# Decoder layer with gated convolutions, layer norms and spatially gated feed-forward

A Trainium2 kernel in Tile, and a series of changes to it. Each change is traced through the code, then its result is given.

The kernel keeps 520 token columns (512 prompt, 8 sample) on the free axis and channels on partitions, and splits both operands of its weight products into a high and a low F32R part, so that each such product is three TensorE matmuls into PSUM. ScalarE and VectorE evacuate PSUM, run the gates, convolutions and norms, and write the next operands into tagged slots (`X`, `Y`, `R`, `T`, `B`, `W`). Most weight units stream in through `need`, which loads jobs ahead of use, and some pairs of units go through `Seven`, a seven-product block scheme that is advanced by `stop` between the matmuls of other units. The v units are transposed, measured with `bn_stats` and spilled to DRAM; `v_finish` turns the statistics into `mv`, `rs` and `nmr` and also writes `rowsum` and `mixs`, and `fetch` and `mix_unit` use these later. All semaphores come from the order in which the code issues accesses to each tile.

## The inputs

The reference program's inputs, by name, type and shape:

~~~text
x_prompt: float32 [1, 512, 1024]
x_sample: float32 [8, 1, 1024]
cache_conv_a: float32 [1, 8, 30, 1024]
cache_conv_b: float32 [1, 8, 2, 1024]
w_in_ab: float32 [1, 1024, 7168]
conv_a_w: float32 [1, 31, 1024]
conv_a_b: float32 [1, 1024]
norm_a_g: float32 [1, 1024]
norm_a_b: float32 [1, 1024]
conv_b_w: float32 [1, 3, 1024]
w_out_ab: float32 [1, 2048, 1024]
w_in_c: float32 [1, 1024, 6144]
w_s_c: float32 [1, 8, 128, 128]
b_s_c: float32 [1, 8, 128]
norm_v_g: float32 [1, 2048]
norm_v_b: float32 [1, 2048]
w_out_c: float32 [1, 2048, 1024]
ln_g: float32 [2, 1024]
ln_b: float32 [2, 1024]
~~~

## The kernel

This version passes the check below.

~~~python
import math
from contextlib import ExitStack
import concourse.bass as bass
import concourse.tile as tile
from concourse import mybir
from concourse._compat import with_exitstack
from concourse.masks import make_identity
F32 = mybir.dt.float32
F32R = mybir.dt.float32r
BF16 = mybir.dt.bfloat16
AF = mybir.ActivationFunctionType
ALU = mybir.AluOpType
AX = mybir.AxisListType
P = 128
D = 1024
E2 = 2048
SEQ = 512
NS = 8
T = SEQ + NS
TH = T // 2
KT = 8
WA = 31
WB = 3
PADA = WA - 1
PADB = WB - 1
NH = 8
NC = 4
ALPHA = 4.0 ** 0.25
EPS = 1e-5
PA_W = 0
PA_B = 31
PA_G = 32
PA_BB = 33
PB_W = 34
LN0_G, LN0_B, LN1_G, LN1_B = 37, 38, 39, 40
NPA = 41
WSLOTS = 12
NRAW = 4
AHEAD = 10
VPAIRS = (7, 10, 13)
FORMS_AT = (2, 3, 4, 5)
V_FINISH = 1
def _plan(text):
    return [(t[0], *map(int, t[1:])) for t in text.split()]
PLAN = (
    _plan("u01 u2 g01 g2 u34 u5 g34 g5 u67 g6 g7"),
    _plan("u01 u2 g01 g2 u34 u5 g34 g5 u67 g6 g7"),
)
CUT = 260
NWARM = 28
DVE_BIAS = (5, 7)
@with_exitstack
def decoder_kernel(
    ctx: ExitStack,
    tc: tile.TileContext,
    xT: bass.AP,
    w0: bass.AP,
    wu: bass.AP,
    cache_a: bass.AP,
    cache_b: bass.AP,
    pa_in: bass.AP,
    pv_in: bass.AP,
    wsT_in: bass.AP,
    bs_in: bass.AP,
    ws00_in: bass.AP,
    y_out: bass.AP,
    cap_out: bass.AP,
    cas_out: bass.AP,
    cbp_out: bass.AP,
    cbs_out: bass.AP,
    vs_out: bass.AP,
):
    nc = tc.nc
    const = ctx.enter_context(tc.tile_pool(name="const", bufs=1))
    slots = ctx.enter_context(tc.tile_pool(name="slots", bufs=1))
    wpool = ctx.enter_context(tc.tile_pool(name="wpool", bufs=1))
    tpool = ctx.enter_context(tc.tile_pool(name="tpool", bufs=1))
    tiny = ctx.enter_context(tc.tile_pool(name="tiny", bufs=1))
    cps = ctx.enter_context(tc.tile_pool(name="cps", bufs=2, space=bass.MemoryType.PSUM))
    zps = ctx.enter_context(tc.tile_pool(name="zps", bufs=2, space=bass.MemoryType.PSUM))
    mps = ctx.enter_context(tc.tile_pool(name="mps", bufs=2, space=bass.MemoryType.PSUM))
    spill = ctx.enter_context(tc.tile_pool(name="spill", bufs=1, space=bass.MemoryType.DRAM))
    def xs_slot(dt, name):
        return slots.tile([P, T], dt, tag="X", name=name, bufs=16)
    def y_slot(dt, name, n=T):
        return slots.tile([P, n], dt, tag="Y", name=name, bufs=17)
    def r_slot(name, dt=F32, shape=(P, T)):
        return slots.tile(list(shape), dt, tag="R", name=name, bufs=16)
    def tmp(name):
        return tpool.tile([P, T], F32, tag="T", name=name, bufs=7)
    def btmp(name):
        return tpool.tile([P, T], F32, tag="B", name=name, bufs=4)
    def zt(name):
        return zps.tile([P, 2, 512], F32, tag="z", name=name)
    def mt(name):
        return mps.tile([P, 512], F32, tag="m", name=name)
    def zh(z):
        return z[:, :, :TH]
    def two(t):
        return t.rearrange("p (a b) -> p a b", a=2)
    def hs(h):
        return slice(h * TH, (h + 1) * TH)
    def w_slot(name, shape=(P, KT, P), tag="W"):
        return wpool.tile(list(shape), F32R, tag=tag, name=name, bufs={"W": WSLOTS, "M": 3, "raw": NRAW}[tag])
    def load_raw(n):
        raw = wpool.tile([P, KT, P], F32, tag="raw", name=f"raw_{n}", bufs=NRAW)
        nc.sync.dma_start(raw, wu[n - 2])
        return raw
    class Chain:
        def __init__(self):
            self.last = None
        def add(self, make):
            if self.last is None:
                self.last = make().ins
            else:
                with tc.issue_after(self.last):
                    ins = make().ins
                self.last = ins
    casts = Chain()
    def high(out, src, n):
        if n >= 72 + min(VPAIRS, default=16):
            casts.add(lambda: nc.scalar.copy(out, src))
        else:
            nc.scalar.copy(out, src)
    def parts(n, raw, tags=("W", "W"), kind="w"):
        hi = w_slot(f"{kind}hi_{n}", tag=tags[0])
        high(hi, raw, n)
        lo = w_slot(f"{kind}lo_{n}", tag=tags[1])
        if n in BY_DMA and kind == "w":
            nc.scalar.mul(lo, raw, -1.0)
            nc.gpsimd.dma_start(lo, wu[n - 2], accum_op=ALU.add)
        else:
            nc.vector.tensor_tensor(lo, raw, hi.bitcast(F32), op=ALU.subtract)
        return hi, lo
    def load_unit(n):
        return parts(n, load_raw(n), EXTRA.get(n, ("W", "W")))
    def load_pair(n1, n2):
        r1, r2 = load_raw(n1), load_raw(n2)
        w = {}
        def part(key, src, n):
            t = w_slot(f"w{key}_{n1}", (P, 2, 4, P))
            high(t[:, 0], src, n)
            nc.vector.tensor_tensor(t[:, 1], src, t[:, 0].bitcast(F32), op=ALU.subtract)
            w[key] = lambda k: (t[:, 0, k], t[:, 1, k])
        part("a11", r1[:, :4], n1)
        nc.vector.tensor_tensor(r2[:, :4], r2[:, :4], r2[:, 4:], op=ALU.add)
        part("s1", r2[:, :4], n2)
        part("a12", r1[:, 4:], n1)
        nc.vector.tensor_tensor(r1[:, :4], r1[:, :4], r2[:, :4], op=ALU.add)
        part("s2", r1[:, :4], n1)
        part("a22", r2[:, 4:], n2)
        nc.vector.tensor_tensor(r2[:, 4:], r1[:, :4], r2[:, 4:], op=ALU.subtract)
        part("s3", r2[:, 4:], n2)
        nc.vector.tensor_tensor(r1[:, 4:], r1[:, 4:], r1[:, :4], op=ALU.add)
        part("s4", r1[:, 4:], n1)
        return w
    BY_DMA = set(range(10, 50)) | set(range(72, 78))
    EXTRA = {}
    for base in (64, 128):
        EXTRA[base + 6] = ("M", "M")
        EXTRA[base + 7] = ("M", "raw")
    JOBS = [(n,) for n in range(2, 72)]
    v = 0
    while v < 16:
        JOBS += [(72 + v, 73 + v)] if v in VPAIRS else [(72 + v,)]
        v += 2 if v in VPAIRS else 1
    def c_unit(half, tag, i):
        return 88 + 24 * half + 8 * (i // 4) + (0 if tag == "u" else 4) + i % 4
    for half in range(2):
        JOBS += [tuple(c_unit(half, tag, i) for i in ii) for tag, *ii in PLAN[half]]
        JOBS += [(88 + 24 * half + n,) for n in range(16, 24)]
    place = {job: j for j, job in enumerate(JOBS)}
    loaded = []
    def need(*job):
        j = place[job]
        ahead = lambda: sum(2 if len(q) == 1 else 7 for q in JOBS[j + 1 : len(loaded)])
        while len(loaded) < len(JOBS) and (len(loaded) <= j or ahead() < AHEAD):
            q = JOBS[len(loaded)]
            loaded.append(load_unit(*q) if len(q) == 1 else load_pair(*q))
        return loaded[j]
    def unit(n):
        return need(n)
    def mm(ps, w, ah, al, c):
        hi, lo = w
        for k in range(KT):
            for j, (a, b) in enumerate(((hi, ah), (lo, ah), (hi, al))):
                nc.tensor.matmul(
                    ps,
                    a[:, k, :],
                    b[k][:, c],
                    start=(k == 0 and j == 0),
                    stop=(k == KT - 1 and j == 2),
                )
    def halves(z):
        return [z[:, h, :] for h in range(2)]
    def mm2(z, w, ah, al, ks=range(KT)):
        hi, lo = w
        for k in ks:
            for h in range(2):
                for j, (a, b) in enumerate(((hi, ah), (lo, ah), (hi, al))):
                    nc.tensor.matmul(
                        z[h][:, :TH],
                        a[:, k, :],
                        b[k][:, hs(h)],
                        start=(k == 0 and j == 0),
                        stop=(k == KT - 1 and j == 2),
                    )
    warm = const.tile([P, P], BF16, name="warm")
    nc.vector.memset(warm, 1.0)
    wps = mt("warm")
    for j in range(NWARM):
        nc.tensor.matmul(wps[:, :P], warm, warm, start=True, stop=True)
    xh, xl = [], []
    w0h, w0l = [], []
    zg = zt("z_first")
    z0 = [[zg[:, j, :] for j in range(2)]]
    z0.append([cps.tile([P, SEQ], F32, tag="cv", name=f"z_first{j}") for j in range(2)])
    for k in range(KT):
        x = tmp(f"x_{k}")
        if k % 4 == 0:
            raw = wpool.tile([P, 4, 2, P], F32, tag="raw", name=f"raw_s{k}", bufs=NRAW)
            w0h.append(wpool.tile([P, 4, 2, P], F32R, tag="W", name=f"whi_s{k}", bufs=WSLOTS))
            w0l.append(wpool.tile([P, 4, 2, P], F32R, tag="W", name=f"wlo_s{k}", bufs=WSLOTS))
        q, j = k // 4, k % 4
        nc.sync.dma_start(raw[:, j], w0[:, k])
        cuts = 2 if k == 0 else 1
        for cut in range(cuts):
            c = slice(cut * T // cuts, (cut + 1) * T // cuts)
            nc.sync.dma_start(x[:, c], xT[:, k, c])
        h = xs_slot(F32R, f"xh_{k}")
        lo = xs_slot(F32R, f"xl_{k}")
        if k == 0:
            nc.vector.tensor_copy(w0h[q][:, j], raw[:, j])
        else:
            nc.scalar.copy(w0h[q][:, j], raw[:, j])
        nc.vector.tensor_tensor(w0l[q][:, j], raw[:, j], w0h[q][:, j].bitcast(F32), op=ALU.subtract)
        for cut in range(cuts):
            c = slice(cut * T // cuts, (cut + 1) * T // cuts)
            nc.scalar.copy(h[:, c], x[:, c])
            nc.vector.tensor_tensor(lo[:, c], x[:, c], h[:, c].bitcast(F32), op=ALU.subtract)
        xh.append(h)
        xl.append(lo)
        for m, (a, b) in enumerate(((w0h, xh), (w0l, xh), (w0h, xl))):
            for e in range(2):
                for hf in range(2):
                    nc.tensor.matmul(
                        z0[e][hf][:, :TH],
                        a[q][:, j, e, :],
                        b[k][:, hs(hf)],
                        start=(k == 0 and m == 0),
                        stop=(k == KT - 1 and m == 2),
                    )
    loaded.append(load_unit(2))
    pa = const.tile([P, KT, NPA], F32, name="pa")
    nc.sync.dma_start(pa, pa_in)
    ones_r = const.tile([P, P], F32R, name="ones_r")
    ones_d = ones_r.bitcast(F32)
    nc.gpsimd.memset(ones_d, 1.0 / D)
    ones_h = const.tile([P, P], F32, name="ones_h")
    nc.gpsimd.memset(ones_h, 2.0 / D)
    ident = const.tile([P, P], F32, name="ident")
    make_identity(nc, ident)
    eps = const.tile([P, 1], F32, name="eps")
    nc.gpsimd.memset(eps, EPS)
    neg_half = const.tile([P, NS], F32, name="neg_half")
    nc.gpsimd.memset(neg_half, -0.5)
    loaded.extend(load_unit(m) for m in range(3, 7))
    xs = []
    for j in range(2):
        t = wpool.tile([P, 4, NS, WA], F32, tag="M", name=f"xs_{j}", bufs=3)
        nc.sync.dma_start(t, cache_a[:, 4 * j : 4 * j + 4])
        xs.append(t)
    xb = tiny.tile([P, KT, NS, WB], F32, name="xb")
    nc.sync.dma_start(xb, cache_b)
    pv = const.tile([P, 2 * KT, 2], F32, name="pv")
    nc.sync.dma_start(pv, pv_in)
    ws00 = const.tile([P, NH], F32, name="ws00")
    nc.sync.dma_start(ws00, ws00_in)
    cA, sB = [], []
    apads, chs = [], []
    BG = 100000
    def one(j, name):
        if j % 2:
            return zt(name)[:, 0, :]
        return cps.tile([P, SEQ], F32, tag="cv", name=name)
    def soon():
        return tc.high_priority(3000)
    def background():
        return tc.high_priority(-BG)
    def conv_pair(pair):
        with background():
            acc = {}
            for i in pair:
                acc[i] = cps.tile([P, SEQ], F32, tag="cv", name=f"acc_{i}")
                nc.scalar.mul(acc[i], apads[i][:, 0:SEQ], pa[:, i, PA_W : PA_W + 1])
            for j in range(1, WA):
                for i in pair:
                    nc.vector.scalar_tensor_tensor(
                        acc[i],
                        apads[i][:, j : j + SEQ],
                        pa[:, i, PA_W + j : PA_W + j + 1],
                        acc[i],
                        op0=ALU.mult,
                        op1=ALU.add,
                    )
            for i in pair:
                nc.scalar.activation(
                    cA[i][:, :SEQ], acc[i], AF.Identity, bias=pa[:, i, PA_B : PA_B + 1]
                )
    n = 0
    for i in range(KT):
        if i == 0:
            z = zg
        else:
            z = zt(f"z_gate{i}")
            mm2(halves(z), unit(n), xh, xl)
        n += 1
        sg = tmp(f"sg_{i}")
        nc.scalar.activation(two(sg), zh(z), AF.Sigmoid)
        if i > 0:
            z = zt(f"z_val{i}")
            mm2(halves(z), unit(n), xh, xl)
        n += 1
        ap = y_slot(F32, f"apad_{i}", PADA + T)
        apads.append(ap)
        nc.gpsimd.memset(ap[:, :PADA], 0.0)
        if i == 0:
            for h in range(2):
                nc.vector.tensor_tensor(
                    ap[:, PADA + h * TH : PADA + (h + 1) * TH], z0[1][h][:, :TH], sg[:, hs(h)], op=ALU.mult
                )
        else:
            nc.vector.tensor_tensor(two(ap[:, PADA:]), zh(z), two(sg), op=ALU.mult)
        nc.gpsimd.tensor_copy(xs[i // 4][:, i % 4, :, PADA], ap[:, PADA + SEQ :])
        nc.gpsimd.dma_start(cap_out[:, i, :], ap[:, SEQ : SEQ + PADA])
        cA.append(r_slot(f"cA_{i}"))
        if i % 2 == 1:
            conv_pair((i - 1, i))
        z = zt(f"z_c{i}")
        mm2(halves(z), unit(n), xh, xl)
        n += 1
        c = tmp(f"c_{i}")
        nc.scalar.copy(two(c), zh(z))
        z = zt(f"z_h{i}")
        mm2(halves(z), unit(n), xh, xl)
        n += 1
        ch = y_slot(F32, f"ch_{i}", PADB + T)
        chs.append(ch)
        nc.gpsimd.memset(ch[:, :PADB], 0.0)
        nc.vector.tensor_tensor(two(ch[:, PADB:]), zh(z), two(c), op=ALU.mult)
        nc.gpsimd.tensor_copy(xb[:, i, :, PADB], ch[:, PADB + SEQ :])
        nc.gpsimd.dma_start(cbp_out[:, i, :], ch[:, SEQ : SEQ + PADB])
        s = r_slot(f"sB_{i}")
        sB.append(s)
        nc.scalar.mul(s[:, :SEQ], ch[:, 0:SEQ], pa[:, i, PB_W : PB_W + 1])
        for j in range(1, WB):
            nc.vector.scalar_tensor_tensor(
                s[:, :SEQ],
                ch[:, j : j + SEQ],
                pa[:, i, PB_W + j : PB_W + j + 1],
                s[:, :SEQ],
                op0=ALU.mult,
                op1=ALU.add,
            )
    nc.gpsimd.dma_start(cbs_out, xb)
    prodb = btmp("prodb")[:, : KT * NS * WB].rearrange("p (a b c) -> p a b c", a=KT, b=NS)
    nc.vector.tensor_tensor(
        prodb,
        xb,
        pa[:, :, None, PB_W : PB_W + WB].to_broadcast([P, KT, NS, WB]),
        op=ALU.mult,
    )
    sbs = tiny.tile([P, KT, NS], F32, name="sbs")
    nc.vector.tensor_reduce(sbs, prodb, axis=AX.X, op=ALU.add)
    for i in range(KT):
        nc.scalar.copy(sB[i][:, SEQ:], sbs[:, i, :])
    with background():
        for j in range(2):
            nc.gpsimd.dma_start(cas_out[:, 4 * j : 4 * j + 4], xs[j])
            proda = wpool.tile([P, 4, NS, WA], F32, tag="M", name=f"proda_{j}", bufs=3)
            nc.vector.tensor_tensor(
                proda,
                xs[j],
                pa[:, 4 * j : 4 * j + 4, None, PA_W : PA_W + WA].to_broadcast([P, 4, NS, WA]),
                op=ALU.mult,
            )
            cas = tiny.tile([P, 4, NS], F32, name=f"cas_{j}")
            nc.vector.tensor_reduce(cas, proda, axis=AX.X, op=ALU.add)
            for i in range(4 * j, 4 * j + 4):
                nc.scalar.activation(
                    cA[i][:, SEQ:], cas[:, i - 4 * j, :], AF.Identity, bias=pa[:, i, PA_B : PA_B + 1]
                )
    def mean_of(m, src, name):
        both = tpool.tile([P, T], F32R, tag="B", name=f"parts_{name}", bufs=4)
        nn = src.shape[-1]
        hi, lo = both[:, :nn], both[:, TH : TH + nn]
        nc.scalar.copy(hi, src)
        nc.vector.tensor_tensor(lo, src, hi.bitcast(F32), op=ALU.subtract)
        nc.tensor.matmul(m, ones_r, hi, start=True, stop=False)
        nc.tensor.matmul(m, ones_r, lo, start=False, stop=True)
    def col_stats(dst, src, func, bias=0.0):
        for h in range(2):
            m = mt("st")
            mean_of(m[:, :TH], src[:, hs(h)], f"col_{h}")
            nc.scalar.activation(dst[:, hs(h)], m[:, :TH], func, bias=bias)
    for i in range(KT):
        z = zt(f"z_post{i}")
        mm2(halves(z), unit(n), xh, xl)
        n += 1
        nc.vector.tensor_tensor(two(sB[i]), zh(z), two(sB[i]), op=ALU.mult)
    def split_y(i, g, other, tag, parts):
        h = y_slot(F32R, f"yh_{tag}{i}")
        lo = y_slot(F32R, f"yl_{tag}{i}")
        for j in range(parts):
            c = slice(j * T // parts, (j + 1) * T // parts)
            nc.vector.tensor_tensor(g[:, c], g[:, c], other[:, c], op=ALU.mult)
            nc.scalar.copy(h[:, c], g[:, c])
            nc.vector.tensor_tensor(lo[:, c], g[:, c], h[:, c].bitcast(F32), op=ALU.subtract)
        yh.append(h)
        yl.append(lo)
    def gated(br, tag):
        nonlocal n
        for i in range(KT):
            z = zt(f"z_g{tag}{i}")
            mm2(halves(z), unit(n), xh, xl)
            n += 1
            g = tmp(f"silu_{tag}{i}")
            if i == KT - 1:
                for h in range(2):
                    nc.scalar.activation(g[:, hs(h)], z[:, h, :TH], AF.Silu)
            else:
                nc.scalar.activation(two(g), zh(z), AF.Silu)
            split_y(i, g, br[i], tag, 2 if i == KT - 1 else 1)
    def norm_a():
        ssq = None
        tot = btmp("tot_a")
        nc.vector.tensor_tensor(tot, cA[0], cA[1], op=ALU.add)
        for i in range(2, KT):
            nc.vector.tensor_tensor(tot, tot, cA[i], op=ALU.add)
        mean = btmp("mean_a")
        col_stats(mean, tot, AF.Copy)
        for i in range(KT):
            nc.vector.tensor_tensor(cA[i], cA[i], mean, op=ALU.subtract)
            sq = btmp(f"sq_a{i}")
            nc.scalar.activation(sq, cA[i], AF.Square)
            if ssq is None:
                ssq = sq
            else:
                nc.vector.tensor_tensor(ssq, ssq, sq, op=ALU.add)
        rstd = btmp("rstd_a")
        col_stats(rstd, ssq, AF.Sqrt, bias=eps)
        nc.vector.reciprocal(rstd, rstd)
        for i in range(KT):
            nc.vector.tensor_tensor(cA[i], cA[i], rstd, op=ALU.mult)
            nc.scalar.activation(
                cA[i],
                cA[i],
                AF.Silu,
                scale=pa[:, i, PA_G : PA_G + 1],
                bias=pa[:, i, PA_BB : PA_BB + 1],
            )
    yh, yl = [], []
    gated(sB, "b")
    norm_a()
    res = []
    for d in range(KT):
        xr = tmp(f"xr_{d}")
        nc.sync.dma_start(xr, xT[:, d, :])
        r = r_slot(f"r_{d}")
        if d == 2:
            z = [cps.tile([P, SEQ], F32, tag="cv", name=f"z_o{d}{h}") for h in range(2)]
            mm2(z, unit(n), yh, yl)
            for h in range(2):
                nc.vector.scalar_tensor_tensor(
                    r[:, hs(h)], xr[:, hs(h)], ALPHA, z[h][:, :TH], op0=ALU.mult, op1=ALU.add
                )
        else:
            z = zt(f"z_o{d}")
            mm2(halves(z), unit(n), yh, yl)
            nc.vector.scalar_tensor_tensor(two(r), two(xr), ALPHA, zh(z), op0=ALU.mult, op1=ALU.add)
        n += 1
        res.append(r)
    yh, yl = [], []
    gated(cA, "a")
    def out_part(base, c0, c1, yh, yl, res, lnc, done, last=False, pool_sub=()):
        c = slice(c0, c1)
        nn = c1 - c0
        key = f"{base}_{c0}"
        tot = ssq = tot2 = None
        fold = KT - 1 if last else KT
        for d in range(KT):
            zb = one(d, f"z_p{key}_{d}")[:, :nn]
            mm(zb, unit(base + d), yh, yl, c)
            r = res[d][:, c]
            with soon():
                nc.vector.tensor_tensor(r, zb, r, op=ALU.add)
            if d == 1:
                tot = btmp(f"tot_{key}")[:, :nn]
                nc.vector.tensor_tensor(tot, res[0][:, c], r, op=ALU.add)
            elif d in (2, 3):
                nc.vector.tensor_tensor(tot, tot, r, op=ALU.add)
            if d < 3:
                continue
            if d == 3:
                sh = mt(f"shift_{key}")
                nc.tensor.matmul(sh[:, :nn], ones_h, tot, start=True, stop=True)
                for e in (4, 5, 0, 1, 2, 3, 6, 7):
                    nc.vector.tensor_tensor(res[e][:, c], res[e][:, c], sh[:, :nn], op=ALU.subtract)
            for e in range(4) if d == 3 else (d,):
                sq = tmp(f"sq_{key}_{e}")[:, :nn]
                nc.scalar.activation(sq, res[e][:, c], AF.Square)
                if e == 0:
                    ssq = sq
                elif e < fold:
                    nc.vector.tensor_tensor(ssq, ssq, sq, op=ALU.add)
            if d == 5:
                tot2 = btmp(f"tot2_{key}")[:, :nn]
                nc.vector.tensor_tensor(tot2, res[4][:, c], r, op=ALU.add)
            elif 5 < d < fold:
                nc.vector.tensor_tensor(tot2, tot2, r, op=ALU.add)
        def norm():
            m = mt(f"mean_{key}")
            q = mt(f"sqs_{key}")
            if last:
                nc.tensor.matmul(m[:, :nn], ones_d, tot2, start=True, stop=False)
                nc.tensor.matmul(m[:, :nn], ones_d, res[7][:, c], start=False, stop=True)
                nc.tensor.matmul(q[:, :nn], ones_d, ssq, start=True, stop=False)
                nc.tensor.matmul(q[:, :nn], ones_d, sq, start=False, stop=True)
            else:
                mean_of(m[:, :nn], tot2, f"tot_{key}")
                mean_of(q[:, :nn], ssq, f"ssq_{key}")
            msq = btmp(f"msq_{key}")[:, :nn]
            nc.scalar.activation(msq, m[:, :nn], AF.Square)
            if pool_sub:
                ms = btmp(f"ms_{key}")[:, :nn]
                nc.scalar.copy(ms, m[:, :nn])
            rstd = btmp(f"rstd_{key}")[:, :nn]
            with soon():
                nc.vector.tensor_tensor(rstd, q[:, :nn], msq, op=ALU.subtract)
                nc.scalar.activation(rstd, rstd, AF.Sqrt, bias=eps)
                nc.vector.reciprocal(rstd, rstd)
            for d in range(KT):
                r = res[d][:, c]
                if d in pool_sub:
                    nc.gpsimd.tensor_tensor(r, r, ms, op=ALU.subtract)
                else:
                    nc.vector.tensor_tensor(r, r, m[:, :nn], op=ALU.subtract)
            for d in range(KT):
                r = res[d][:, c]
                g = pa[:, d, lnc : lnc + 1]
                bias = pa[:, d, lnc + 1 : lnc + 2]
                if last:
                    if d % 4 == 0:
                        out = wpool.tile([P, 4, nn], F32, tag="raw", name=f"out_{d}", bufs=NRAW)
                    o = out[:, d % 4, :]
                    nc.vector.tensor_tensor(r, r, rstd, op=ALU.mult)
                    if d in DVE_BIAS:
                        nc.vector.tensor_scalar(o, r, g, bias, op0=ALU.mult, op1=ALU.add)
                    else:
                        nc.scalar.activation(o, r, AF.Identity, scale=g, bias=bias)
                    if d % 2 == 1:
                        e = d % 4
                        nc.sync.dma_start(y_out[:, d - 1 : d + 1, c], out[:, e - 1 : e + 1, :])
                    continue
                nc.vector.tensor_tensor(r, r, rstd, op=ALU.mult)
                nc.scalar.activation(r, r, AF.Identity, scale=g, bias=bias)
                done(d, c0, c1)
        return norm
    x1h = [None] * KT
    x1l = [None] * KT
    last_act = [None]
    def split_x1(d, c0, c1):
        c = slice(c0, c1)
        if c0 == 0:
            x1h[d] = xs_slot(F32R, f"x1h_{d}")
            x1l[d] = xs_slot(F32R, f"x1l_{d}")
        last_act[0] = nc.scalar.copy(x1h[d][:, c], res[d][:, c]).ins
        nc.vector.tensor_tensor(
            x1l[d][:, c], res[d][:, c], x1h[d][:, c].bitcast(F32), op=ALU.subtract
        )
    out_part(n, 0, TH, yh, yl, res, LN0_G, split_x1)()
    out_part(n, TH, T, yh, yl, res, LN0_G, split_x1)()
    n += KT
    NV = 2 * KT
    NVF = 6
    vt = [None] * NV
    vtok = [None] * NV
    vs = tiny.tile([P, NV, NS], F32, name="vs")
    stats = y_slot(F32, "stats", NC * NV * 6).rearrange("p (a b c) -> p a b c", a=NC, b=NV)
    def v_tok(i):
        nc.gpsimd.tensor_copy(vs[:, i, :], vt[i][:, SEQ:])
        m = mt(f"vt_{i}")
        for c in range(NC):
            nc.tensor.transpose(m[:, c * P : (c + 1) * P], vt[i][:, c * P : (c + 1) * P], ident)
        t = tmp(f"vtok_{i}")[:, :SEQ]
        nc.scalar.copy(t, m)
        for c in range(NC):
            nc.vector.bn_stats(stats[:, c, i, :], t[:, c * P : (c + 1) * P])
        vtok[i] = spill.tile([P, SEQ], F32, name=f"vd_{i}")
        nc.gpsimd.dma_start(vtok[i], t)
    xf = [[None] * 4 for _ in range(4)]
    def x_forms(k):
        b11, b12 = res[k][:, hs(0)], res[k][:, hs(1)]
        b21, b22 = res[k + 4][:, hs(0)], res[k + 4][:, hs(1)]
        full = [tmp(f"xf_{k}_{j}") for j in range(2)]
        f = [full[j // 2][:, hs(j % 2)] for j in range(4)]
        nc.vector.tensor_tensor(f[0], b11, b12, op=ALU.subtract)
        nc.vector.scalar_tensor_tensor(f[1], f[0], -1.0, b22, op0=ALU.mult, op1=ALU.subtract)
        nc.vector.tensor_tensor(f[2], b22, b12, op=ALU.subtract)
        nc.vector.scalar_tensor_tensor(f[3], f[1], -1.0, b21, op0=ALU.mult, op1=ALU.subtract)
        for j in range(2):
            hi = r_slot(f"xfh{j}_{k}", F32R)
            nc.scalar.copy(hi, full[j])
            lo = r_slot(f"xfl{j}_{k}", F32R)
            nc.vector.tensor_tensor(lo, full[j], hi.bitcast(F32), op=ALU.subtract)
            for o in range(2):
                xf[2 * j + o][k] = (hi[:, hs(o)], lo[:, hs(o)])
    def product(ps, a, b, first=False):
        for k in range(4):
            (ah, al), (bh, bl) = a(k), b(k)
            for j, (p, q) in enumerate(((ah, bh), (al, bh), (ah, bl))):
                nc.tensor.matmul(
                    ps, p, q, start=(first and k == 0 and j == 0), stop=(k == 3 and j == 2),
                    skip_group_check=True,
                )
    class Seven:
        def __init__(self, key, job, c1, c2):
            self.key, self.job, self.c1, self.c2 = key, job, c1, c2
        def x(self, half, h):
            return lambda k: (x1h[4 * half + k][:, hs(h)], x1l[4 * half + k][:, hs(h)])
        def f(self, j):
            return lambda k: xf[j - 1][k]
        def copy(self, out, src):
            with soon():
                nc.scalar.copy(out, src)
        def add(self, out, src):
            with soon():
                nc.vector.tensor_tensor(out, out, src, op=ALU.add)
        def p1(self):
            self.w = need(*self.job)
            z = zt(f"z_{self.key}")
            self.b1, self.b2 = z[:, 0, :TH], z[:, 1, :TH]
            product(self.b1, self.w["a11"], self.x(0, 0), True)
            self.copy(self.c1[:, hs(0)], self.b1)
        def p5(self):
            product(self.b2, self.w["s1"], self.f(1), True)
        def p2(self):
            b3 = cps.tile([P, SEQ], F32, tag="cv", name=f"z_{self.key}_2")[:, :TH]
            product(b3, self.w["a12"], self.x(1, 0), True)
            self.add(self.c1[:, hs(0)], b3)
        def p6(self):
            product(self.b1, self.w["s2"], self.f(2))
            self.copy(self.c1[:, hs(1)], self.b1)
        def p7(self):
            product(self.b1, self.w["s3"], self.f(3))
            self.copy(self.c2[:, hs(1)], self.b1)
            self.add(self.c2[:, hs(1)], self.b2)
        def p4(self):
            product(self.b1, self.w["a22"], self.f(4))
            self.copy(self.c2[:, hs(0)], self.b1)
        def p3(self):
            product(self.b2, self.w["s4"], self.x(1, 1))
            self.add(self.c1[:, hs(1)], self.b2)
        def steps(self):
            self.p1()
            self.p5()
            self.p2()
            self.p6()
            yield
            self.p7()
            yield
            self.p4()
            self.p3()
    for i in range(NVF):
        z = one(i, f"z_v{i}_0")[:, :TH]
        mm(z, unit(n + i), x1h, x1l, hs(0))
        vt[i] = y_slot(F32, f"v_{i}")
        with soon():
            nc.scalar.copy(vt[i][:, hs(0)], z)
    for i in range(NVF):
        z = one(i, f"z_v{i}_1")[:, :TH]
        mm(z, unit(n + i), x1h, x1l, hs(1))
        t = vt[i]
        with tc.issue_after(last_act[0]):
            nc.scalar.activation(t[:, hs(0)], t[:, hs(0)], AF.Gelu_apprx_tanh)
        nc.scalar.activation(t[:, hs(1)], z, AF.Gelu_apprx_tanh)
        if i > 0:
            v_tok(i - 1)
        if i in FORMS_AT:
            x_forms(FORMS_AT.index(i))
    wt = wpool.tile([P, NH, P], F32, tag="M", name="wt", bufs=3)
    nc.gpsimd.dma_start(wt, wsT_in)
    bs = wpool.tile([P, NH, P], F32, tag="M", name="bs", bufs=3)
    nc.gpsimd.dma_start(bs, bs_in)
    nc.gpsimd.affine_select(
        wt, wt, pattern=[[0, NH], [1, P]], compare_op=ALU.is_ge, fill=0.0, base=0, channel_multiplier=-1
    )
    wth, wtl = [], []
    for j in range(2):
        w = wt[:, 4 * j : 4 * j + 4, :].rearrange("p a b -> p (a b)")
        wth.append(y_slot(F32R, f"wth_{j}", SEQ))
        wtl.append(y_slot(F32R, f"wtl_{j}", SEQ))
        nc.gpsimd.tensor_copy(wth[j], w)
        nc.gpsimd.tensor_tensor(wtl[j], w, wth[j].bitcast(F32), op=ALU.subtract)
    flight = [iter(()), lambda: None]
    def stop(last=False):
        for _ in flight[0]:
            if not last:
                return
    waiting = [NVF - 1]
    def tok():
        if waiting:
            v_tok(waiting.pop(0))
    def v_gelu(i, src, sign=1.0):
        nc.scalar.activation(two(vt[i]), src, AF.Gelu_apprx_tanh, scale=sign)
        waiting.append(i)
    i = NVF
    while i < NV:
        pair = i in VPAIRS
        if pair:
            for j in range(2):
                vt[i + j] = y_slot(F32, f"v_{i + j}")
            flight[0] = Seven(f"v{i}", (n + i, n + i + 1), vt[i], vt[i + 1]).steps()
            stop()
            tok()
            i += 2
            if i == NV:
                break
        z = zt(f"z_v{i}")
        for j in range(2):
            mm2(halves(z), unit(n + i), x1h, x1l, range(4 * j, 4 * j + 4))
            stop(j == 1)
            tok()
        if pair:
            v_gelu(i - 2, two(vt[i - 2]))
            v_gelu(i - 1, two(vt[i - 1]), -1.0)
        vt[i] = y_slot(F32, f"v_{i}")
        v_gelu(i, zh(z))
        if i in FORMS_AT:
            x_forms(FORMS_AT.index(i))
        i += 1
    if NV - 2 in VPAIRS:
        def last_v():
            v_gelu(NV - 2, two(vt[NV - 2]))
            v_gelu(NV - 1, two(vt[NV - 1]), -1.0)
        flight[1] = last_v
    n += NV
    mv = tiny.tile([P, NC, 2], F32, name="mv")
    rs = tiny.tile([P, NC], F32, name="rs")
    nmr = tiny.tile([P, NC], F32, name="nmr")
    mixs = tiny.tile([P, NV, NS], F32, name="mixs")
    rowsum = wpool.tile([P, NH, P], F32, tag="M", name="rowsum", bufs=3)
    def v_finish():
        while waiting:
            tok()
        for c in range(NC):
            nc.vector.bn_aggr(mv[:, c, :], stats[:, c, :, :].rearrange("p a b -> p (a b)"))
        nc.vector.tensor_scalar_add(rs, mv[:, :, 1], EPS)
        nc.gpsimd.tensor_tensor(rs, rs, neg_half[:, :NC], op=ALU.pow)
        nc.vector.scalar_tensor_tensor(nmr, mv[:, :, 0], -1.0, rs, op0=ALU.mult, op1=ALU.mult)
        for j in range(2):
            m = mt(f"rows_{j}")
            nc.tensor.matmul(m, ones_r, wth[j], start=True, stop=False)
            nc.tensor.matmul(m, ones_r, wtl[j], start=False, stop=True)
            nc.scalar.mul(
                rowsum[:, 4 * j : 4 * j + 4, :].rearrange("p a b -> p (a b)"), m, float(D)
            )
        ssum = tiny.tile([P, NS], F32, name="ssum")
        nc.vector.tensor_reduce(ssum, vs.rearrange("p a b -> p b a"), axis=AX.X, op=ALU.add)
        m = mt("vs_mean")
        nc.tensor.matmul(m[:, :NS], ones_d, ssum, start=True, stop=True)
        smean = tiny.tile([P, NS], F32, name="smean")
        nc.vector.tensor_scalar_mul(smean, m[:, :NS], 0.5)
        bc = lambda t: t[:, None, :].to_broadcast([P, NV, NS])
        nc.vector.tensor_tensor(vs, vs, bc(smean), op=ALU.subtract)
        vq = mixs
        nc.vector.tensor_tensor(vq, vs, vs, op=ALU.mult)
        qsum = tiny.tile([P, NS], F32, name="qsum")
        nc.vector.tensor_reduce(qsum, vq.rearrange("p a b -> p b a"), axis=AX.X, op=ALU.add)
        m = mt("vs_var")
        nc.tensor.matmul(m[:, :NS], ones_d, qsum, start=True, stop=True)
        srs = tiny.tile([P, NS], F32, name="srs")
        nc.vector.tensor_scalar(srs, m[:, :NS], 0.5, EPS, op0=ALU.mult, op1=ALU.add)
        nc.gpsimd.tensor_tensor(srs, srs, neg_half, op=ALU.pow)
        nc.vector.tensor_tensor(vs, vs, bc(srs), op=ALU.mult)
        pb = lambda j: pv[:, :, j : j + 1].to_broadcast([P, NV, NS])
        nc.vector.tensor_tensor(vs, vs, pb(0), op=ALU.mult)
        nc.vector.tensor_tensor(vs, vs, pb(1), op=ALU.add)
        nc.gpsimd.dma_start(vs_out, vs)
        four = lambda t: t.rearrange("p (a c) b -> p a c b", c=2)
        nc.vector.tensor_tensor(
            four(mixs), four(vs), ws00[:, :, None, None].to_broadcast([P, NH, 2, NS]), op=ALU.mult
        )
        nc.vector.tensor_tensor(
            four(mixs), four(mixs), bs[:, :, None, 0:1].to_broadcast([P, NH, 2, NS]), op=ALU.add
        )
    def fetch(i):
        t = tmp(f"vback_{i}")[:, :SEQ]
        nc.sync.dma_start(t, vtok[i])
        for c in range(NC):
            b = t[:, c * P : (c + 1) * P]
            if c < 2:
                nc.vector.tensor_scalar(
                    b, b, mv[:, c, 0:1], rs[:, c : c + 1], op0=ALU.subtract, op1=ALU.mult
                )
            else:
                nc.scalar.activation(
                    b, b, AF.Identity, scale=rs[:, c : c + 1], bias=nmr[:, c : c + 1]
                )
        return t
    def mix_unit(i, back):
        h = i // 2
        cm = tpool.tile([P, P], F32, tag="cm", name=f"cm_{i}", bufs=2)
        nc.vector.scalar_tensor_tensor(
            cm, rowsum[:, h, :], pv[:, i, 1:2], bs[:, h, :], op0=ALU.mult, op1=ALU.add
        )
        m = mt(f"mix_{i}")
        for c in range(NC):
            nc.tensor.matmul(
                m[:, c * P : (c + 1) * P], back[:, c * P : (c + 1) * P], wt[:, h, :], start=True, stop=True
            )
        t = tmp(f"mix_{i}")
        nc.vector.scalar_tensor_tensor(
            t[:, :SEQ].rearrange("p (c t) -> p c t", c=NC),
            m.rearrange("p (c t) -> p c t", c=NC),
            pv[:, i, 0:1],
            cm[:, None, :].to_broadcast([P, NC, P]),
            op0=ALU.mult,
            op1=ALU.add,
        )
        nc.gpsimd.tensor_copy(t[:, SEQ:], mixs[:, i, :])
        return t
    back = {}
    def finish(i, u, g):
        nc.vector.tensor_tensor(u, u, g, op=ALU.mult)
        split_y(i, u, mix_unit(i, back[i]), "c", 1)
    funcs = Chain()
    def follow():
        then, flight[1] = flight[1], lambda: None
        then()
    us = {}
    def gated(tag, i, t):
        if tag == "u":
            us[i] = t
        else:
            finish(i, us.pop(i), t)
    def c_item(half, k):
        tag, *idx = PLAN[half][k]
        ii = [8 * half + i for i in idx]
        job = tuple(c_unit(half, tag, i) for i in idx)
        func = {"u": AF.Gelu_apprx_tanh, "g": AF.Silu}[tag]
        if tag == "g":
            back.update((i, fetch(i)) for i in ii)
        ts = [{"u": btmp, "g": tmp}[tag](f"{tag}_{i}") for i in ii]
        def ends():
            for t, sign in zip(ts, (1.0, -1.0)):
                funcs.add(lambda: nc.scalar.activation(t, t, func, scale=sign))
            for i, t in zip(ii, ts):
                gated(tag, i, t)
        if len(job) == 2:
            stop(True)
            follow()
            flight[:] = [Seven(f"{tag}{ii[0]}", job, *ts).steps(), ends]
            stop()
            return
        z = zt(f"z_{tag}{ii[0]}")
        for j in range(2):
            mm2(halves(z), unit(*job), x1h, x1l, range(4 * j, 4 * j + 4))
            stop(j == 1)
        with soon():
            last = nc.scalar.copy(two(ts[0]), zh(z)).ins
        with tc.issue_after(last):
            follow()
            ends()
    def c_half(half):
        for k in range(len(PLAN[half])):
            c_item(half, k)
            if half == 0 and k == V_FINISH:
                v_finish()
        stop(True)
        follow()
    yh, yl = [], []
    c_half(0)
    r1 = []
    for d in range(KT):
        z = zt(f"z_q{d}")
        mm2(halves(z), unit(104 + d), yh, yl)
        r = tmp(f"r1_{d}")
        nc.vector.scalar_tensor_tensor(
            two(r), two(x1h[d].bitcast(F32)), ALPHA, zh(z), op0=ALU.mult, op1=ALU.add
        )
        nc.vector.scalar_tensor_tensor(
            r, x1l[d].bitcast(F32), ALPHA, r, op0=ALU.mult, op1=ALU.add
        )
        t = spill.tile([P, T], F32, name=f"rd_{d}")
        nc.gpsimd.dma_start(t, r)
        r1.append(t)
    yh, yl = [], []
    c_half(1)
    res = []
    for d in range(KT):
        r = r_slot(f"r2_{d}")
        nc.sync.dma_start(r, r1[d])
        res.append(r)
    n = 128
    def store(d, c0, c1):
        nc.sync.dma_start(y_out[:, d, c0:c1], res[d][:, c0:c1])
    out_part(n, 0, CUT, yh, yl, res, LN1_G, store, pool_sub=range(KT))()
    out_part(n, CUT, T, yh, yl, res, LN1_G, store, last=True, pool_sub=(3, 4, 5, 6, 7))()
def _units(w, e0, e1):
    w = w[:, e0:e1]
    n = (e1 - e0) // P
    return w.reshape(KT, P, n, P).transpose(2, 1, 0, 3)
def _chan(a, n):
    a = a.reshape(a.shape[:-1] + (n, P))
    k = a.ndim
    return a.transpose((k - 1, k - 2) + tuple(range(k - 2)))
def kernel(**inputs):
    import numpy as np
    import concourse.bacc as bacc
    from concourse.bass_utils import run_bass_kernel_spmd
    a = {k: np.asarray(v) for k, v in inputs.items()}
    x = np.concatenate([a["x_prompt"][0], a["x_sample"][:, 0]], axis=0)
    xT = _chan(x, KT)
    wab, woab = a["w_in_ab"][0], a["w_out_ab"][0]
    wc, woc = a["w_in_c"][0], a["w_out_c"][0]
    val, gate = _units(wab, 0, D), _units(wab, D, 2 * D)
    post, pre = _units(wab, 2 * D, 3 * D), _units(wab, 3 * D, 4 * D)
    hh, ga, gb = _units(wab, 4 * D, 5 * D), _units(wab, 5 * D, 6 * D), _units(wab, 6 * D, 7 * D)
    first = np.stack([gate, val, pre, hh], axis=1).reshape(4 * KT, P, KT, P)
    u, v, g = _units(wc, 0, E2), _units(wc, E2, 2 * E2), _units(wc, 2 * E2, 3 * E2)
    parts = [first, post, gb, _units(woab[D:], 0, D), ga, _units(woab[:D], 0, D), v]
    for half in range(2):
        for q in range(2):
            s = slice(8 * half + 4 * q, 8 * half + 4 * q + 4)
            parts += [u[s], g[s]]
        parts.append(_units(woc[half * D : (half + 1) * D], 0, D))
    wu = np.concatenate(parts, axis=0)
    w0 = wu[:2].transpose(1, 2, 0, 3)
    ca = _chan(a["cache_conv_a"][0], KT)
    ca = np.concatenate([ca, np.zeros(ca.shape[:3] + (1,), ca.dtype)], axis=3)
    cb = _chan(a["cache_conv_b"][0], KT)
    cb = np.concatenate([cb, np.zeros(cb.shape[:3] + (1,), cb.dtype)], axis=3)
    pa = np.concatenate(
        [
            a["conv_a_w"][0],
            a["conv_a_b"],
            a["norm_a_g"],
            a["norm_a_b"],
            a["conv_b_w"][0],
            a["ln_g"][0:1],
            a["ln_b"][0:1],
            a["ln_g"][1:2],
            a["ln_b"][1:2],
        ],
        axis=0,
    )
    pa = _chan(pa, KT)
    pv = _chan(np.concatenate([a["norm_v_g"], a["norm_v_b"]], axis=0), 2 * KT)
    wsT = a["w_s_c"][0].transpose(2, 0, 1)
    bs = np.broadcast_to(a["b_s_c"][0][None], (P, NH, P))
    ws00 = np.broadcast_to(a["w_s_c"][0][:, 0, 0][None], (P, NH))
    ins = {
        "xT": xT, "w0": w0, "wu": wu[2:], "cache_a": ca, "cache_b": cb, "pa": pa, "pv": pv,
        "wsT": wsT, "bs": bs, "ws00": ws00,
    }
    outs = {
        "y": (P, KT, T),
        "cap": (P, KT, PADA),
        "cas": (P, KT, NS, WA),
        "cbp": (P, KT, PADB),
        "cbs": (P, KT, NS, WB),
        "vs": (P, 2 * KT, NS),
    }
    nc = bacc.Bacc("TRN2", target_bir_lowering=False, num_devices=1)
    arrays, args = {}, []
    for name, arr in ins.items():
        arr = np.ascontiguousarray(arr)
        arrays[f"in_{name}"] = arr
        args.append(nc.dram_tensor(f"in_{name}", arr.shape, F32, kind="ExternalInput").ap())
    for name, shape in outs.items():
        args.append(nc.dram_tensor(f"out_{name}", shape, F32, kind="ExternalOutput").ap())
    with tile.TileContext(nc, schedule_with_timeline_sim=True) as tc:
        decoder_kernel(tc, *args)
    r = run_bass_kernel_spmd(nc, [arrays], core_ids=[0]).results[0]
    y = r["out_y"].transpose(2, 1, 0).reshape(T, D)
    back = lambda t, w: t.transpose(2, 3, 1, 0).reshape(NS, w, D)
    return (
        y[None, :SEQ],
        y[SEQ:, None, :],
        r["out_cap"].transpose(2, 1, 0).reshape(1, 1, PADA, D),
        back(r["out_cas"], WA)[None, :, 1:],
        r["out_cbp"].transpose(2, 1, 0).reshape(1, 1, PADB, D),
        back(r["out_cbs"], WB)[None, :, 1:],
        r["out_vs"].transpose(2, 1, 0).reshape(1, NS, 1, E2),
    )
~~~

## The check

Each version is built for the chip and then run in the instruction-level simulator with its race detector on. The run must end, and the outputs must be finite and agree with the reference within bounds. A version can fail by a data race (a PSUM bank conflict among them), a semaphore race, a deadlock, NaN or inf, wrong values, a read of memory that it has not written, or a refusal by the build. The simulator fills memory that was never written with NaN and refuses most reads of bytes that still belong to an earlier tile. Tile gives a tile its slot at its first write; tiles of one tag take their slots in the order in which the code first writes them, while other ready work may be reordered; a deadlock over slots is found when the kernel is built.

## Change 1, to the kernel above

~~~diff
--- before.py
+++ after.py
@@ -37,8 +37,8 @@
 WSLOTS = 12
 NRAW = 4
 AHEAD = 10
-VPAIRS = (7, 10, 13)
-FORMS_AT = (2, 3, 4, 5)
+VPAIRS = (10, 13)
+FORMS_AT = (4, 5, 6, 7)
 V_FINISH = 1
 def _plan(text):
     return [(t[0], *map(int, t[1:])) for t in text.split()]
@@ -608,13 +608,11 @@
         nc.vector.scalar_tensor_tensor(f[1], f[0], -1.0, b22, op0=ALU.mult, op1=ALU.subtract)
         nc.vector.tensor_tensor(f[2], b22, b12, op=ALU.subtract)
         nc.vector.scalar_tensor_tensor(f[3], f[1], -1.0, b21, op0=ALU.mult, op1=ALU.subtract)
-        for j in range(2):
-            hi = r_slot(f"xfh{j}_{k}", F32R)
-            nc.scalar.copy(hi, full[j])
-            lo = r_slot(f"xfl{j}_{k}", F32R)
-            nc.vector.tensor_tensor(lo, full[j], hi.bitcast(F32), op=ALU.subtract)
-            for o in range(2):
-                xf[2 * j + o][k] = (hi[:, hs(o)], lo[:, hs(o)])
+        for j in range(4):
+            t = r_slot(f"xf{j}_{k}", F32R, (P, 2, TH))
+            nc.scalar.copy(t[:, 0], f[j])
+            nc.vector.tensor_tensor(t[:, 1], f[j], t[:, 0].bitcast(F32), op=ALU.subtract)
+            xf[j][k] = t
     def product(ps, a, b, first=False):
         for k in range(4):
             (ah, al), (bh, bl) = a(k), b(k)
@@ -629,7 +627,7 @@
         def x(self, half, h):
             return lambda k: (x1h[4 * half + k][:, hs(h)], x1l[4 * half + k][:, hs(h)])
         def f(self, j):
-            return lambda k: xf[j - 1][k]
+            return lambda k: (xf[j - 1][k][:, 0], xf[j - 1][k][:, 1])
         def copy(self, out, src):
             with soon():
                 nc.scalar.copy(out, src)
~~~

The change drops the paired v job at 7, moves the four `x_forms` calls to v units 4 to 7, and stores each form as one tile with its high and low parts side by side. Two things are to be checked: whether the sixteen `xf` tiles find tag `R` slots already released by `cA` and `res`, and whether `xf` is complete for all four k before `Seven.f` first reads it.

`r_slot` gives tag `R` 16 slots. The eight `res` tiles follow the eight `sB` tiles, last read in `gated(sB, "b")`; `cA` holds the other eight until `gated(cA, "a")`. `x_forms(0)` reads `res[0]` and `res[4]` after `out_part`, whose matmuls consume every `yh` and `yl`, so every `cA` has been read by then. Each call writes four tiles, and a `(P, 2, TH)` tile is as large as `(P, T)`. Each call reads its two `res` tiles into `full` before writing any `t`, and no later line reads them. Through k = 1, 8 tiles meet the 8 `cA` slots; through k = 2, 12 meet 8 + 6; through k = 3, 16 meet 16. No `xf` tile waits on a `res` tile that a later call reads.

The calls fall at i = 4 and 5 in the second `NVF` loop and at the end of i = 6 and 7 in the `while` loop. The first `Seven` is built at i = 10, where `p5` calls `self.f(1)`, so all sixteen entries exist. For each k the lambda from `f` gives `t[:, 0]` and `t[:, 1]`, 260 columns each, as `product` unpacks them.

Verdict: it passes the check.

Result: the version passed the check.

## Change 2, on top of change 1

~~~diff
--- before.py
+++ after.py
@@ -39,7 +39,7 @@
 AHEAD = 10
 VPAIRS = (10, 13)
 FORMS_AT = (4, 5, 6, 7)
-V_FINISH = 1
+V_FINISH = 2
 def _plan(text):
     return [(t[0], *map(int, t[1:])) for t in text.split()]
 PLAN = (
~~~

The change raises `V_FINISH` from 1 to 2, so `v_finish` is called after the third item of `PLAN[0]` instead of the second. Two things are to be checked: whether `rowsum` and `mixs` are written before the first `mix_unit` reads them, and whether `mv`, `rs` and `nmr` are written before the first `fetch` reads them.

`PLAN[0]` begins `u01`, `u2`, `g01`, `g2`, which are k = 0 to 3. `mix_unit` is called only from `finish`, and `finish` only from `gated` with tag "g". For the pair `g01` that call sits in `ends`, which `c_item` stores in `flight` and leaves; `follow()` runs it in item 3. `c_half` now calls `v_finish` between items 2 and 3, so `rowsum` and `mixs` are written before the first `mix_unit` reads them.

`fetch` is not deferred in this way. Item 2 runs `back.update((i, fetch(i)) for i in ii)` with ii = [0, 1], ahead of its matmuls. Each `fetch` loads a spilled tile and issues four blocks: c = 0 and 1 on VectorE with `mv[:, c, 0:1]` and `rs`, c = 2 and 3 on ScalarE with `rs` and `nmr`.

The only writers of these tiles stand in `v_finish`, starting with `nc.vector.bn_aggr(mv[:, c, :], ...)`. Dependencies follow the order in which the code issues accesses, so `bn_aggr` is held behind the reads and nothing holds the reads behind it. `mv` is read with no byte of it written.

Verdict: it reads memory that it has not written, or goes out of bounds.

Result: the version read memory that it had not written, or went out of bounds.

~~~text
RuntimeError: Attempt to read data for sbuf tensor mv_6434 (id: 571) accessed memory that's uninitialized
~~~

## Change 3, to the kernel above

~~~diff
--- before.py
+++ after.py
@@ -37,9 +37,9 @@
 WSLOTS = 12
 NRAW = 4
 AHEAD = 10
-VPAIRS = (7, 10, 13)
-FORMS_AT = (2, 3, 4, 5)
-V_FINISH = 1
+VPAIRS = (10, 13)
+FORMS_AT = (4, 5, 6, 7)
+V_FINISH = 2
 def _plan(text):
     return [(t[0], *map(int, t[1:])) for t in text.split()]
 PLAN = (
~~~

The change sets `VPAIRS` to (10, 13), moves the `x_forms` calls to v units 4 to 7, and calls `v_finish` one `PLAN[0]` item later. Two things are to be checked: whether `v_finish` has written `mv`, `rs` and `nmr` before any `fetch` uses them, and whether the `xfh` and `xfl` tiles get tag `R` slots without waiting on `res` tiles that later `x_forms` calls still read.

`c_half` runs `c_item(half, k)` first and tests `k == V_FINISH` after it. Item 2 of `PLAN[0]` is `g01`, a "g" item, so its `c_item` executes `back.update((i, fetch(i)) for i in ii)` for units 0 and 1. `fetch` issues VectorE `tensor_scalar` blocks that take `mv[:, c, 0:1]` and `rs[:, c : c + 1]`, and ScalarE blocks that take `rs` and `nmr`. The sole writers are `bn_aggr`, the `rs` lines and the `nmr` line of `v_finish`, all issued after item 2 returns. A write issued later can only be made to wait for these reads. The `mv` operand is therefore read before its first write.

Tag `R` has 16 slots, eight held by `res` and eight freed by `cA`. Each `x_forms` call copies from `res[k]` and `res[k + 4]` into `full` before writing two `xfh` and two `xfl` tiles. The totals 4, 8, 12 and 16 meet 10, 12, 14 and 16 released slots, so no call waits on a `res` tile that a later call reads. The slots hold; the statistics do not, and the two fetched tiles are normalised with unwritten bytes.

Verdict: it reads memory that it has not written, or goes out of bounds.

Result: the version read memory that it had not written, or went out of bounds.

~~~text
RuntimeError: Attempt to read data for sbuf tensor mv_6418 (id: 571) accessed memory that's uninitialized
~~~

## Change 4, on top of change 1

~~~diff
--- before.py
+++ after.py
@@ -37,9 +37,9 @@
 WSLOTS = 12
 NRAW = 4
 AHEAD = 10
-VPAIRS = (10, 13)
+VPAIRS = (8, 11, 14)
 FORMS_AT = (4, 5, 6, 7)
-V_FINISH = 1
+V_FINISH = 2
 def _plan(text):
     return [(t[0], *map(int, t[1:])) for t in text.split()]
 PLAN = (
~~~

The change pairs the v units at 8, 11 and 14 instead of 10 and 13, and calls `v_finish` after the third item of `PLAN[0]`. Two things are to be checked: whether `last_v` has put units 14 and 15 into `waiting` before `v_finish` drains it, and whether each `fetch` is issued after the writes of `mv`, `rs` and `nmr` that it depends on.

With `VPAIRS = (8, 11, 14)` the `while` loop reaches i = 14, builds the `Seven`, runs it to its first `yield`, pops unit 11 with `tok()` and breaks at i = 16. `waiting` then holds 12 and 13. Since `NV - 2 in VPAIRS`, `flight[1]` is `last_v`. Item 0 of `PLAN[0]`, the pair `u01`, calls `stop(True)`, which issues `p7`, `p4` and `p3`, and then `follow()`, which runs `last_v` and appends 14 and 15. `v_finish` comes after item 2, so its `while waiting` loop drains all four units.

Item 2 is `g01`. Its `c_item` calls `fetch(0)` and `fetch(1)` before it sets up the products. For c = 2 and 3, `fetch` issues a ScalarE activation with `scale=rs[:, c : c + 1], bias=nmr[:, c : c + 1]`; for c = 0 and 1, VectorE reads `mv` and `rs`.

`nmr` has one writer, the `scalar_tensor_tensor` in `v_finish`, issued once item 2 has returned. The activations wait for the DMA into `t`, which carries no dependency on that writer. They take `nmr` as bias while none of its bytes has been written.

Verdict: it reads memory that it has not written, or goes out of bounds.

Result: the version read memory that it had not written, or went out of bounds.

~~~text
RuntimeError: Attempt to read data for sbuf tensor nmr_6392 (id: 575) accessed memory that's uninitialized
~~~

## Change 5, to the kernel above

~~~diff
--- before.py
+++ after.py
@@ -37,9 +37,9 @@
 WSLOTS = 12
 NRAW = 4
 AHEAD = 10
-VPAIRS = (7, 10, 13)
-FORMS_AT = (2, 3, 4, 5)
-V_FINISH = 1
+VPAIRS = (8, 11, 14)
+FORMS_AT = (4, 5, 6, 7)
+V_FINISH = 2
 def _plan(text):
     return [(t[0], *map(int, t[1:])) for t in text.split()]
 PLAN = (
~~~

The change shifts the paired v units to 8, 11 and 14, moves the `x_forms` calls to v units 4 to 7, and sets `V_FINISH` to 2. Two things are to be checked: whether the `fetch` calls of the first g item in `PLAN[0]` come after `v_finish` writes `mv`, `rs` and `nmr`, and whether all four `x_forms` calls precede the `Seven` at unit 8.

In `c_item`, a "g" item calls `fetch` at once: `back.update((i, fetch(i)) for i in ii)` precedes both the pair branch and the single branch. The first "g" item of `PLAN[0]` is `g01` at k = 2. `c_half` tests `k == V_FINISH` only after `c_item` returns, so with the value 2 `v_finish` follows `fetch(0)` and `fetch(1)`.

Those two calls issue ScalarE activations for c = 2 and 3 with `scale=rs[:, c : c + 1], bias=nmr[:, c : c + 1]`, and VectorE blocks for c = 0 and 1 on `mv` and `rs`. `v_finish` holds every write of the three tiles, and `nmr` is written once, from `mv` and `rs`. These writes are later accesses, so they wait on the reads and the reads wait only for the reload of `t`.

`x_forms` runs at i = 4 and 5 in the second `NVF` loop and at the end of i = 6 and 7 in the `while` loop, with k = 0 to 3. The first `Seven` is built at i = 8, so `p5` finds `xf` complete. That place holds, but the activations of `g01` use `nmr` as bias before any write of it.

Verdict: it reads memory that it has not written, or goes out of bounds.

Result: the version read memory that it had not written, or went out of bounds.

~~~text
RuntimeError: Attempt to read data for sbuf tensor nmr_6376 (id: 575) accessed memory that's uninitialized
~~~
